# A change to a kernel

A Trainium2 kernel in raw Bass. Each change is traced through the code before it is run; then its result is given, and at the end why.

## The inputs

From the reference program:

~~~python
D_MODEL = 1024
BATCH = 1
SEQ = 512
DEPTH = 2
CTX_LEN = 256
GRID_W = 64
HEAD_DIM = 64
N_HEADS_A = (D_MODEL // 2) // HEAD_DIM
N_KV_A = N_HEADS_A // 4
GQA_GROUP = N_HEADS_A // N_KV_A
WINDOW = 128
BLOCK = 128
BAND = BLOCK + 2 * WINDOW
CONV_CH = D_MODEL // 4
CONV_W = 3
DIFF_DIM = 32
N_HEADS_C = (D_MODEL // 4) // (2 * DIFF_DIM)
N_EXPERTS = 16
EXPERT_FF = D_MODEL
CAPACITY_FACTOR = 2
ROPE_THETA = 10000.0
EPS = 1e-6
NEG_INF = -1e30
A_Q = N_HEADS_A * HEAD_DIM
A_KV = N_KV_A * HEAD_DIM
C_QK = N_HEADS_C * 2 * DIFF_DIM
C_V = N_HEADS_C * 2 * DIFF_DIM
PROJ_SPLITS = (A_Q, A_KV, A_KV, CONV_CH, CONV_CH, CONV_CH, C_QK, C_QK, C_V)
PROJ_DIM = A_Q + 2 * A_KV + 3 * CONV_CH + 2 * C_QK + C_V
MIX_DIM = A_Q + CONV_CH + C_V
kernel_name = 'hybrid_parallel_heads_ec_moe_dit'
_drawn_inputs = setup_inputs
def setup_inputs(seed: int = 0) -> dict:
    key = jax.random.key(seed)
    ks = jax.random.split(key, 20)
    D = D_MODEL
    f32 = jnp.float32
    def nrm(k, shape, s):
        return jax.random.normal(k, shape, f32) * s
    return {
        'x': nrm(ks[0], (BATCH, SEQ, D), 1.0),
        'c': nrm(ks[1], (BATCH, D), 1.0),
        'ctx': nrm(ks[2], (BATCH, CTX_LEN, D), 1.0),
        'c_ctx': nrm(ks[3], (D,), 1.0),
        'w_ada': nrm(ks[4], (DEPTH, D, 6 * D), 0.5 * D ** -0.5),
        'b_ada': nrm(ks[5], (DEPTH, 6 * D), 0.02),
        'norm1': 1.0 + nrm(ks[6], (DEPTH, D), 0.02),
        'norm2': 1.0 + nrm(ks[7], (DEPTH, D), 0.02),
        'w_in': nrm(ks[8], (DEPTH, D, PROJ_DIM), D ** -0.5),
        'w_out': nrm(ks[9], (DEPTH, MIX_DIM, D), MIX_DIM ** -0.5),
        'attn_sink': nrm(ks[10], (DEPTH, N_HEADS_A), 0.5),
        'conv_w': nrm(ks[11], (DEPTH, CONV_W, CONV_CH), CONV_W ** -0.5),
        'diff_lambda': nrm(ks[12], (DEPTH, 4, DIFF_DIM), 0.1),
        'diff_subln': 1.0 + nrm(ks[13], (DEPTH, 2 * DIFF_DIM), 0.02),
        'router': nrm(ks[14], (DEPTH, D, N_EXPERTS), D ** -0.5),
        'w_gate': nrm(ks[15], (DEPTH, N_EXPERTS, D, EXPERT_FF), D ** -0.5),
        'w_up': nrm(ks[16], (DEPTH, N_EXPERTS, D, EXPERT_FF), D ** -0.5),
        'w_down': nrm(ks[17], (DEPTH, N_EXPERTS, EXPERT_FF, D), EXPERT_FF ** -0.5),
        'norm_final': 1.0 + nrm(ks[18], (D,), 0.02),
    }
def setup_inputs(seed=0):
    import zlib
    import numpy as np
    out = dict(_drawn_inputs(seed))
    spreads = {}
    factors = {'norm1': 5.367,
     'norm2': 6.235,
     'attn_sink': 8.0,
     'diff_subln': 190.915,
     'norm_final': 23.819,
     'diff_lambda': 2.739}
    for name, (base, spread) in spreads.items():
        noise = np.random.default_rng([zlib.crc32(name.encode()), seed]).standard_normal(out[name].shape)
        drawn = base * np.exp(spread * noise) if base else spread * noise
        out[name] = __import__('jax').numpy.asarray(drawn.astype(out[name].dtype))
    for name, factor in factors.items():
        out[name] = (out[name] * factor).astype(out[name].dtype)
    return out
~~~

## The kernel

This version passes the check below. Parts that the changes do not touch are left out, as marked.

~~~python
import math
from contextlib import ExitStack
import numpy as np
import concourse.bass as bass
from concourse import mybir
F32 = mybir.dt.float32
F32R = mybir.dt.float32r
BF16 = mybir.dt.bfloat16
U32 = mybir.dt.uint32
ALU = mybir.AluOpType
ACT = mybir.ActivationFunctionType
AX_X = mybir.AxisListType.X
AX_XY = mybir.AxisListType.XY
P = 128
# ... lines 15 to 20 left out
HEAD = 64
DIFF = 32
CAPACITY_FACTOR = 2
# ... lines 24 to 33 left out
        for axis in ((pos // GRID_W).astype(np.float32), (pos % GRID_W).astype(np.float32)):
# ... lines 35 to 52 left out
def build_program(nc, x, ctx, w_ada, w_adat, w_ahead, c_rows, w_in, w_out, router, w_gate, w_up, w_down, norm_final, small_in, rope, numbers, out):
    DEPTH, D = w_adat.shape[0], x.shape[2]
# ... lines 55 to 57 left out
    SEQ, CTX = x.shape[1], ctx.shape[1]
    NX, NC = SEQ // P, CTX // P
    NB = NX + NC
    T = NB * P
    KD = D // P
    NE = router.shape[3]
    F = w_gate.shape[5]
    KF = F // P
    CAPX, CAPC = CAPACITY_FACTOR * SEQ // NE, CAPACITY_FACTOR * CTX // NE
# ... lines 67 to 76 left out
    def sb(name, shape, dt=F32):
        return es.enter_context(nc.sbuf_tensor(name, shape, dt))
    def sem(name):
        return es.enter_context(nc.semaphore(name))
# ... lines 81 to 86 left out
    BIG = 7680
# ... lines 88 to 115 left out
    PADX, PADC = SEQ + 2, CTX + 2
# ... lines 117 to 125 left out
    o_h = [area(BIG + 5120 + D * n, 8, P) for n in range(2)]
# ... lines 127 to 148 left out
    hTs = [area(BIG + 5120 + 16 * CAP, 6, P), area(MOE1 + 16 * CAPX, 4, P)]
    LATE = [SLOT * n for n in range(6)]
    EXTRA = [LATE, [BIG + 11536 + SLOT * n for n in range(4)] + LATE[0:4] + [BIG + 9488]]
    EARLY = [0, 4]
    assert DEPTH == 2
    ident = sb("ident", [P, P])
# ... lines 155 to 157 left out
    LISTS = 80
    sel = sb("sel", [P, NE])
# ... lines 160 to 165 left out
    sink_rest = arena[:, LAMBDAS:LAMBDAS + 16]
    sink_piece = arena[:, LAMBDAS + 16:LAMBDAS + 24].bitcast(BF16)
    cs = sb("cs", [P, KD, 32])
    modrow = sb("modrow", [P, 512])
    lgpart = [modrow[:, P * n:P * n + P] for n in range(2)]
# ... lines 171 to 176 stand in the diff
    nlam = sb("nlam", [P, DEPTH])
    sublc = sb("sublc", [P, DEPTH])
    stat = sb("stat", [P, 3, NB])
    smx = sb("smx", [P, 3, 8])
    rout = sb("rout", [P, DEPTH, KD, 2 * NE])
    aff = sb("aff", [P, NB, NE])
    affm = sb("affm", [P, 2, NB])
    afft = sb("afft", [P, 2, 96])
    vals = sb("vals", [LISTS, CAPX])
    idx = sb("idx", [LISTS, CAPX], U32)
    vpad = sb("vpad", [LISTS, P])
    ipad = sb("ipad", [LISTS, P])
    high = sb("high", [P, 2 * NE])
# ... lines 190 to 192 left out
    spread = sb("spread", [P, 4])
    gT = sb("gT", [P, 2, NE])
# ... lines 195 to 202 left out
    psum = es.enter_context(nc.psum_tensor("psum", [P, 4096], F32))
    def bank(b, n=512, off=0):
        return psum[:, b * 512 + off:b * 512 + off + n]
# ... lines 206 to 254 left out
    def long_place(l, m):
# ... lines 256 to 261 left out
        at = EXTRA[l][x]
# ... lines 263 to 281 left out
        before = sum(len(range(u % LONG_SLOTS, LONG_UNITS, LONG_SLOTS)) for j in range(l))
# ... lines 283 to 293 left out
    s_rout = sem("router_loaded")
# ... lines 295 to 303 left out
    s_norm = [sem("norm_scales1"), sem("norm_scales2")]
# ... lines 305 to 318 left out
    def dlink(e, ins):
        chains["d"] += 1
        ins.then_inc(dch, 1)
        e.wait_ge(dch, chains["d"])
# ... lines 323 to 330 left out
    def nq(l):
        return NB if l < DEPTH - 1 else NX
# ... lines 333 to 358 left out
    def scored(st, x):
        s0 = scores_at(st, x)
        if st.kind == "W":
            return psum[:, s0:s0 + st.width]
        return psum[:, s0:s0 + 1024].rearrange("p (h k) -> p h k", h=2)[:, :, 0:half_keys(st)]
# ... lines 364 to 370 left out
    SQUARES_AT, SQUARE_CHUNKS = 1, 4
    def square_columns(l, c):
        n = nq(l) * P // 2
        return c % 2, slice(c // 2 * n, c // 2 * n + n), n
# ... lines 375 to 380 stand in the diff
        for j in range(6):
            cuts = (0, 3, 6, 8) if l == DEPTH - 1 and j < 4 else (0, 4, 8)
            plan += [(j, "main", range(a, b)) for a, b in zip(cuts, cuts[1:])]
        if l < DEPTH - 1:
# ... lines 385 to 389 left out
    def ends(ks):
        return len(ks) > 0 and ks[-1] == KD - 1
    def conv_results(l, i):
        return sum(ends(ks) for _, _, ks in conv_plan(l)[:max(i, 0)])
    def reader_before(l, i):
        mine = set(ATT[l][i].pt)
        return max([st.pair + 1 for st in ATT[l][:i] if mine & set(st.pt)], default=0)
    def list_groups(l):
# ... lines 398 to 403 stand in the diff
        s |= dict.fromkeys("pa pb".split(), NB - 1)
        s |= dict.fromkeys("rope ropeb".split(), NX)
        s |= dict.fromkeys("qe qde x1 ort orc oxn ot od oa lp lc lg".split(), n)
        s |= dict.fromkeys("S nm exp".split(), 16 * n)
# ... lines 408 to 413 left out
        s |= dict.fromkeys("asub aexp aff aT pad rows ri".split(), len(list_groups(l)))
# ... lines 415 to 417 left out
        both = l < DEPTH - 1
# ... lines 419 to 445 left out
    def stream(b):
        return 0 if b < NX else 1
    def lam_init(l):
        return 0.8 - 0.6 * math.exp(-0.3 * l)
    def row_x(l, t):
        return held[t] if l == DEPTH - 1 else o_x[t % 3]
    def row_n(l, t):
        return h_n[t % 2] if l == DEPTH - 1 else o_n[t % 2]
# ... lines 454 to 496 left out
    def _(sp):
# ... lines 498 to 508 left out
        for l in range(DEPTH):
            base = where[("exp", l)]
            while n < base:
# ... lines 512 to 518 left out
                if n == where[("winD", l)]:
                    sp.wait_ge(free, spent(where[("winC", l, 0)] + LONG_SLOTS) - RING + 1)
                    if l == 0:
                        sp.dma_start(long_slot(l, LONG_SLOTS),
                                     c_rows.rearrange("(a s) k -> a s k", a=1).broadcast_to([P, 2, D])).then_inc(s_crow, 16)
                    else:
                        sp.wait_ge(s_crd, 16)
                        sp.dma_start(c_row(l, 0), silu_row[0:1, :].broadcast_to([P, D])).then_inc(s_crow, 16)
# ... lines 527 to 541 left out
            def load_long(which, expert, m0):
                for q in range(4):
# ... lines 544 to 549 left out
                    if m == RING + EARLY[l]:
                        sp.wait_ge(free, spent(where[("wout", l)]) + 4)
                        if l < DEPTH - 1:
                            sp.wait_ge(*LS[l]("gl", 16))
                            sp.wait_ge(*LS[l]("ot", nq(l)))
# ... lines 555 to 570 left out
        sp.dma_start(fgain, norm_final.rearrange("(a n) -> a n", a=1).broadcast_to([P, D])).then_inc(s_nf, 16)
# ... lines 572 to 576 left out
    def _(pool):
# ... lines 578 to 603 left out
        for l in range(DEPTH):
# ... lines 605 to 637 left out
            for t in range(3):
                pool.dma_start(row_x(l, t), rows(t)).then_inc(L[f"ox{t % 3}"], 16)
            if l == DEPTH - 1:
                pool.wait_ge(*L("ox0", 16))
                pool.dma_start(row_x(l, 3), rows(3)).then_inc(L["ox0"], 16)
            else:
                pool.wait_ge(s_crd, 16)
                pool.dma_start(ahead_c, silu_row.rearrange("(a s) k -> a s k", a=1).broadcast_to([P, 2, D])
# ... lines 646 to 648 left out
            for t in range(nq(l)):
                if l < DEPTH - 1:
                    pool.wait_ge(*L("x1", t + 1))
                    pool.dma_start(res[toks(t), :], o_x[t % 3]).then_inc(L[f"stx{t % 3}"], 16)
                pool.wait_ge(*L("oxn", t + 1))
                pool.dma_start(xnd[toks(t), :], row_n(l, t)).then_inc(L[f"stn{t % 2}"], 16)
                if l < DEPTH - 1:
                    for u in (2 * t + 1, 2 * t + 2):
                        if AHEAD_SLOTS <= u < AHEAD_UNITS:
# ... lines 658 to 663 stand in the diff
            for j in range(2):
                pool.wait_ge(*L(f"stn{j}", 16 * len(range(j, NX, 2))))
            n_tok = CAP if l < DEPTH - 1 else CAPX
            if l == DEPTH - 1:
                pool.wait_ge(*L("lg", nq(l)))
                pool.dma_start(modrow[:], numbers.broadcast_to([P, SEQ])).then_inc(s_num, 16)
            pool.wait_ge(*L("ri", 1))
            plink(pool, pool.tensor_copy(gidx[0:CAPX, :], iT[0:CAPX, 0:1]))
            halves_of = res.rearrange("t (h n) -> (t h) n", h=2)
            quarters_of = res.rearrange("t (j n) -> (t j) n", j=4)
            def gather():
                pool.indirect_dma_start(out=xg[l][0:n_tok, :], out_offset=None, in_=xnd,
                                        in_offset=bass.IndirectOffsetOnAxis(ap=gidx[0:n_tok, 0:1], axis=0)
                                        ).then_inc(L["gat"], 16)
            if l < DEPTH - 1:
                pool.indirect_dma_start(out=xg[l][0:CAPX, :], out_offset=None, in_=xnd[0:SEQ, :],
                                        in_offset=bass.IndirectOffsetOnAxis(ap=gidx[0:CAPX, 0:1], axis=0)
# ... lines 681 to 683 left out
                pool.wait_ge(*L("ri", 2))
                pool.indirect_dma_start(out=xg[l][CAPX:CAP, :], out_offset=None, in_=xnd,
                                        in_offset=bass.IndirectOffsetOnAxis(ap=cidx[:, 0:1], axis=0)
# ... lines 687 to 717 left out
            pool.dma_start(ahead_no, numbers[:, 0:AHEAD * P].broadcast_to([P, AHEAD * P])).then_inc(s_ahead_no, 16)
# ... lines 719 to 754 left out
    def _(act):
        act.dma_start(lamr, small_in[:, SMALL:SMALL + LAMBDAS]).then_inc(s_lamr, 16)
        act.wait_ge(s_const, 1)
        act.dma_start(rout[:, :, :, 0:NE], router).then_inc(s_rout, 16)
# ... lines 759 to 764 left out
        for l in range(DEPTH):
# ... lines 766 to 775 left out
            for i in range(NB + 2):
                if i < NB:
                    t, s = i, stream(i)
                    act.wait_ge(s_norm[0], l + 1)
                    act.wait_ge(*L("nt", t + 1))
                    for k in range(4, 8):
                        ins = act.activation(hT[:, k, toks(t)], bank(1, P, (k - 4) * P), ACT.Identity,
                                             bias=mod[:, l, k, s:s + 1], scale=acol[:, l, 0, k, s:s + 1])
# ... lines 784 to 789 left out
                if 1 <= i <= NB:
# ... lines 791 to 805 left out
                    act.activation(v_sb[:, t, :], bank(kb, P, P), ACT.Copy).then_inc(L["kvc"], 1)
                if i >= 2:
                    t = i - 2
                    if t < nq(l):
                        act.wait_ge(*L("ta", t + 1))
                        act.activation(qT[:, :, toks(t)], bank(6).rearrange("p (a m) -> p a m", a=4), ACT.Copy,
                                       scale=HEAD ** -0.5).then_inc(L["qe"], 1)
# ... lines 813 to 834 left out
            def exponent(st, x):
# ... lines 836 to 842 left out
                act.activation(p, scored(st, x), ACT.Exp,
                               bias=smx[:, 0, u % 8:u % 8 + 1], accum_out=smx[:, 1, u % 8:u % 8 + 1]
                               ).then_inc(L["exp"], 1)
            for i in range(len(steps) + 2):
                j, part, ks = conv_piece(l, i - 1)
                if ends(ks) and j < 2:
                    act.wait_ge(*conv_done(l, j, part))
                    at, n = (1, SEQ) if part == "main" else (PADX + 1, CTX)
                    act.activation(upad[:, j, at:at + n], bank(6, n), ACT.Copy).then_inc(L["ce"], 1)
# ... lines 852 to 854 left out
                if i >= 2:
# ... lines 856 to 859 left out
                    for x, buf in enumerate(st.pt):
                        at, n = turned_at(st, x), len(st.blocks)
                        ins = act.activation(PT[buf][:, 0:n, :],
                                             psum[:, at:at + n * P].rearrange("p (a m) -> p a m", a=n), ACT.Copy)
                    ins.then_inc(L["c4"], 1)
            act.wait_ge(*L("dss", SQUARE_CHUNKS))
            for c in range(SQUARE_CHUNKS):
                cc, cols, _ = square_columns(l, c)
                act.activation(sqd[:, cc, cols], sqd[:, cc, cols], ACT.Sqrt, bias=eps[:]).then_inc(L["drt"], 1)
            act.wait_ge(s_norm[1], l + 1)
            for t in range(nq(l)):
                s = stream(t)
                if t == NX:
                    act.wait_ge(*L("asub", 1))
                    act.activation(aff[:, 0:NX, :], aff[:, 0:NX, :], ACT.Exp).then_inc(L["aexp"], 1)
                    act.activation(rootx[:], eps[:], ACT.Sqrt)
                act.wait_ge(*L("x1", t + 1))
                if t >= 2:
                    act.wait_ge(*L("ot", t - 1))
                    act.wait_ge(*L(f"stn{t % 2}", 16 * (t // 2)))
# ... lines 880 to 896 stand in the diff
                act.activation(lgpart[t % 2], bank(7, P, P * (t % 2)), ACT.Copy).then_inc(L["lc"], 1)
            b0, b1 = list_groups(l)[-1][0:2]
            act.wait_ge(*L("asub", len(list_groups(l))))
            act.activation(aff[:, b0:b1, :], aff[:, b0:b1, :], ACT.Exp).then_inc(L["aexp"], 1)
# ... lines 901 to 905 left out
            act.activation(g2row[l][:, 0:n_col], psum[:, 0:n_col], ACT.Copy).then_inc(L["g2e"], 1)
# ... lines 907 to 909 left out
            def silu(e, units_done):
                act.wait_ge(free, units_done)
                act.activation(sg[l][:, 0:n_col], psum[:, 1024:1024 + n_col], ACT.Silu).then_inc(L["silu"], 1)
# ... lines 913 to 923 left out
    def _(pe):
        mm, tr = pe.matmul, pe.transpose
        pe.wait_ge(s_const, 1)
        pe.wait_ge(s_cs, 1)
        def ada_mm(gi, at=0):
# ... lines 929 to 955 left out
        for l in range(DEPTH):
            L = LS[l]
            last = l == DEPTH - 1
            for i in range(NB + 2):
# ... lines 960 to 989 left out
                if i >= 2:
# ... lines 991 to 1006 left out
                    tr(bank(kbank, P, P), rk[t % 2][:, P:2 * P], ident[:]).then_inc(L["ta"], 1)
# ... lines 1008 to 1100 left out
            def turn(st):
# ... lines 1102 to 1106 left out
                for x in range(len(st.pt)):
                    at = turned_at(st, x)
                    for m in range(len(st.blocks)):
                        ins = tr(psum[:, at + m * P:at + (m + 1) * P], prob[(2 * st.i + x) % NPROB][:, m * P:(m + 1) * P],
                                 ident[:])
                ins.then_inc(L["T"], 1)
            def values(st):
                pe.wait_ge(*L("c4", st.i + 1))
                if st.pair:
                    pe.wait_ge(*L("mix", st.pair))
                a0 = values_at(st)
                if square_chunk(l, st):
                    cc, cols, n = square_chunk(l, st)
                    pe.wait_ge(*L("dsq", (st.i - 4 * nq(l) - SQUARES_AT) // 2 + 1))
# ... lines 1121 to 1126 stand in the diff
                        if st.kind == "D":
                            v = vd_sb[:, kb, (st.n - 1 + x) * 64:(st.n + x) * 64]
                        else:
                            v = v_sb[:, kb, (st.n // 2) * 64:(st.n // 2) * 64 + 64]
                        ins = mm(psum[64 * x:64 * x + 64, a0:a0 + P], v, PT[bufs[x]][:, n, :], start=n == 0,
                                 stop=n == len(st.blocks) - 1)
                ins.then_inc(L["AV"], 1)
            def first_gates(r, ks):
                if ks[0] == 0:
                    pe.wait_ge(s_mod, l + 1)
                for k in ks:
                    ins = mm(bank(gates_at(r), P, k * P), mod[:, l, 16 + k, r:r + 1].broadcast_to([P, P]), ident[:],
                             start=True, stop=True)
                if ks[-1] == KD - 1:
# ... lines 1141 to 1164 left out
            def second_gates():
                pe.wait_ge(*L("x1", nq(l) - 1))
                for k in range(KD):
                    r0, c0 = 64 * (k // 4), (k % 4) * P
                    ins = mm(psum[r0:r0 + CAPX, c0:c0 + P], mod[:, l, 40 + k, 0:1].broadcast_to([P, CAPX]),
                             ident[:], start=True, stop=True)
                if not last:
                    for k in range(KD):
                        r0, c0 = 32 * (k // 2), 512 + (k % 2) * P
                        ins = mm(psum[r0:r0 + CAPC, c0:c0 + P], mod[:, l, 40 + k, 1:2].broadcast_to([P, CAPC]),
                                 ident[:], start=True, stop=True)
                ins.then_inc(L["gx"], 1)
            wo = where[("wout", l)]
            if l == 0:
                pe.wait_ge(s_rout, 16)
            def mixed_rows(t, ks):
                for k in ks:
                    if t == 0 and k % 2 == 0:
                        arrive(pe, wo + k // 2)
                    if k == 6 and t in (0, nq(l) // 2):
                        pe.wait_ge(*L("dnorm", 2 if t == 0 else SQUARE_CHUNKS))
                    for n in range(2):
                        ins = mm(bank(2 * (t % 2) + n), mixc(k)[:, toks(t)], slot(wo + k // 2, 2)[:, k % 2, n * 512:(n + 1) * 512],
                                 start=k == 0, stop=k == KD - 1)
                    if t == nq(l) - 1 and k % 2 == 1:
                        ins.then_inc(free, 1)
# ... lines 1191 to 1210 stand in the diff
                        ins = mm(psum[32 * j:32 * j + 32, 3584 + P * (t % 2):3584 + P * (t % 2) + P],
                                 rout[:, l, 4 * r + j, :], o_h[t % 2][:, 4 * r + j, :], start=r == 0, stop=r == 1)
                ins.then_inc(L["lp"], 1)
            def logits(t):
# ... lines 1215 to 1221 stand in the diff
                for b in range(2):
                    ins = tr(psum[0:rows, LISTS_AT + b * P:LISTS_AT + (b + 1) * P], afft[:, b, 0:rows], ident[:])
                ins.then_inc(L["aT"], 1)
# ... lines 1225 to 1233 stand in the diff
                    if i == 1:
# ... lines 1235 to 1260 stand in the diff
            else:
                turn_lists(1)
            pe.wait_ge(*L("ri", 1))
            pe.wait_ge(*L("g2e", 1))
            def turn_rows(e):
                pe.wait_ge(*L("gat", e * 16 + 16))
                rows, step = (CAPX, CAPX) if last else (CAP, P)
                for k in range(KD):
                    ins = tr(bank(0, rows, k * step), xg[l][0:rows, k * P:(k + 1) * P], ident[0:rows, 0:rows])
                ins.then_inc(L["xt"], 1)
            def product(e, m0, b, lhs, lhs_c, between=None):
                for q in range(4):
# ... lines 1273 to 1276 left out
                    for kk in range(2):
                        k = 2 * q + kk
                        w = weights[:, kk * D:(kk + 1) * D]
                        if last:
                            for n in range(2):
                                ins = mm(psum[64 * n:64 * n + 64, b * 512:(b + 1) * 512], lhs(k),
                                         w[:, n * 512:(n + 1) * 512], start=k == 0, stop=k == KD - 1)
                        else:
                            for n in range(2):
                                for g in range(2):
                                    r0 = 64 * n + 32 * g
# ... lines 1288 to 1308 left out
            def part_of(e, m0, b, lhs, latents, before=None):
                for q in range(4):
# ... lines 1311 to 1314 left out
                    for kk in range(2):
                        k = 2 * q + kk
                        w = weights[:, kk * D:(kk + 1) * D]
                        for j in range(4):
                            r0, n, g = 32 * j, j // 2, j % 2
# ... lines 1320 to 1333 left out
            if last:
                mm(bank(0, NE), ident[:], sel[:], start=True, stop=True).then_inc(L["sa"], 1)
# ... lines 1336 to 1338 left out
            else:
# ... lines 1340 to 1343 left out
                pe.wait_ge(*L("x1", nq(l)))
# ... lines 1345 to 1348 left out
                pe.wait_ge(*L("ri", 2))
# ... lines 1350 to 1429 left out
    def _(dve):
        tt, ts, stt = dve.tensor_tensor, dve.tensor_scalar, dve.scalar_tensor_tensor
# ... lines 1432 to 1444 left out
        for row in (0, 32, 64):
# ... lines 1446 to 1454 left out
        dve.tensor_reduce(lam2[:].rearrange("p l j -> p (l j)"), lamp[:].rearrange("p l j d -> p (l j) d"),
                          axis=AX_X, op=ALU.add).then_inc(s_lamx, 1)
# ... lines 1457 to 1465 left out
        def ada_col(gi, b=1):
# ... lines 1467 to 1470 left out
            tt(mod[:, l, 4 * g:4 * g + 4, :], modsum[:],
               bcol[:, l, 4 * g:4 * g + 4].unsqueeze(2).broadcast_to([P, 4, 2]), ALU.add).then_inc(s_col, 1)
# ... lines 1473 to 1475 left out
        def norm_scales(l, which, n):
            c0, n0 = (8, 32)[which], 16 + 16 * which + 8 * l
            stt(acol[:, l, which, :, 0:n], mod[:, l, c0:c0 + 8, 0:n], 1.0,
                pack[:, n0:n0 + 8].unsqueeze(2).broadcast_to([P, 8, n]), ALU.add, ALU.mult).then_inc(s_norm[which], 1)
        def long_sums(l, first, count):
            n = long_streams(l)
            for o in range(first, first + count):
# ... lines 1483 to 1491 left out
                stt(products[:, o % 3, :], long_slot(l, u % LONG_SLOTS)[:, j, :], 1.0, c_row(l, s), ALU.mult, ALU.mult,
                    accum_out=mod[:, l, LONG_CHUNK + c, s:s + 1]).then_inc(long_sum, 1)
            if count and first + count == LONG_CHUNKS * n:
                dve.wait_ge(*long_summed(l, LONG_UNITS))
                m = mod[:, l, LONG_CHUNK:, 0:n]
                tt(m, m, bcol[:, l, LONG_CHUNK:].unsqueeze(2).broadcast_to([P, LONG_CHUNKS, n]), ALU.add).then_inc(s_mod, 1)
                dve.wait_ge(s_mod, l + 1)
                norm_scales(l, 1, n)
        def ahead_sums(u):
            if u == 0:
                dve.wait_ge(s_ahead_c, 16)
            dve.wait_ge(ahead_landed[u % AHEAD_SLOTS], 16 * (u // AHEAD_SLOTS + 1))
            for o in range(4 * u, 4 * u + 4):
                c, s = divmod(o, 2)
                if o >= 2:
                    dve.wait_ge(ahead_sum, o - 1)
                stt(ahead_p[u == AHEAD_UNITS - 1][:, o % 2, :], ahead_w[u % AHEAD_SLOTS][:, c % 2, :], 1.0, ahead_c[:, s, :], ALU.mult, ALU.mult,
                    accum_out=mod[:, 1, c, s:s + 1]).then_inc(ahead_sum, 1)
            if u == AHEAD_UNITS - 1:
                dve.wait_ge(ahead_sum, 4 * AHEAD_UNITS)
                m = mod[:, 1, 0:2 * AHEAD_UNITS, :]
                tt(m, m, bcol[:, 1, 0:2 * AHEAD_UNITS].unsqueeze(2).broadcast_to([P, 2 * AHEAD_UNITS, 2]), ALU.add
                   ).then_inc(s_ahead_mod, 1)
                dve.wait_ge(s_ahead_mod, 1)
                norm_scales(1, 0, 2)
        def normed(l, t):
# ... lines 1518 to 1522 left out
            ts(n_n[t % 2], n_x[t % 3], stat[:, 2, t:t + 1], None, ALU.mult).then_inc(L["xn"], 1)
# ... lines 1524 to 1528 left out
        dve.wait_ge(s_norm[0], 1)
# ... lines 1530 to 1539 left out
        for l in range(DEPTH):
# ... lines 1541 to 1583 left out
            for i in range(NB + 1):
                long_sums(l, sum(LONG_A[l]) + sum(LONG_D[l][:i]), LONG_D[l][i])
                if i < NX:
# ... lines 1587 to 1594 left out
                    dlink(dve, tt(rq[t % 2].rearrange("p (g d) -> p g d", d=DIFF),
                                  bank(2 + t % 2).rearrange("p (g d) -> p g d", d=DIFF),
                                  C.unsqueeze(1).broadcast_to([P, 16, DIFF]), ALU.mult))
                    tt(rq[t % 2], rq[t % 2], rtmp, ALU.add).then_inc(L["ropeb"], 1)
                if i >= 1:
                    t = i - 1
                    dve.wait_ge(*L("tb", t + 1))
                    h, at = key_place(t)
                    heads = kd[HEAD * h:HEAD * h + HEAD, :, at:at + P].rearrange("p (a x) m -> p x a m", x=2)
                    for x in range(2):
                        ins = dve.tensor_copy(heads[:, x], psum[HEAD * x:HEAD * x + HEAD, 3584:3840]
# ... lines 1606 to 1609 left out
            steps = ATT[l]
            def maximum(st, x):
                u = 2 * st.i + x
                dve.wait_ge(*L("S", u + 1))
                dve.tensor_reduce(smx[:, 0, u % 8:u % 8 + 1], scored(st, x), axis=AX_X if st.kind == "W" else AX_XY, op=ALU.max,
# ... lines 1615 to 1623 stand in the diff
                dve.tensor_copy((dout[:, st.n // 2, :] if st.kind == "D" else mixc(st.n))[:, toks(st.b)],
                                psum[:, a0:a0 + P]).then_inc(L["mix"], 1)
            def strips(part):
                return [(0, 0, SEQ)] * (part == "main") + [(SEQ, PADX, CTX)] * (part == "ctx")
            def convolved(j, part):
                tile, cc = j // 2, j % 2
                dve.wait_ge(*conv_done(l, j, part))
                for c0, p0, n in strips(part):
                    if tile == 1:
                        r = upad[:, cc, p0 + 1:p0 + 1 + n]
                        ins = tt(r, r, bank(6, n), ALU.mult)
                    else:
                        r = convo[:, cc, c0:c0 + n]
                        ins = tt(r, r, bank(6, n), ALU.mult)
                ins.then_inc(L["ce"], 1)
            def taps(j, part, i):
# ... lines 1640 to 1642 left out
                for c0, p0, n in strips(part):
                    r = convo[:, cc, c0:c0 + n]
                    dlink(dve, ts(r, upad[:, cc, p0:p0 + n], w[0], None, ALU.mult))
                    dlink(dve, stt(r, upad[:, cc, p0 + 1:p0 + 1 + n], w[1], r, ALU.mult, ALU.add))
                    dlink(dve, stt(r, upad[:, cc, p0 + 2:p0 + 2 + n], w[2], r, ALU.mult, ALU.add))
            for i in range(len(steps) + 4):
# ... lines 1649 to 1653 left out
                if 1 <= i <= len(steps):
# ... lines 1655 to 1660 left out
                    if st.kind == "D":
                        r = smx[:, 2, u + 1:u + 2]
                        tt(r, r, nlam[:, l:l + 1], ALU.mult).then_inc(L["rl"], 1)
                    else:
                        ts(p0, p0, smx[:, 2, u:u + 1], None, ALU.mult)
                        ts(p1, p1, smx[:, 2, u + 1:u + 2], None, ALU.mult).then_inc(L["scaled"], 1)
# ... lines 1667 to 1669 left out
                if 1 <= i <= len(steps) and steps[i - 1].kind == "D":
                    st = steps[i - 1]
                    u = 2 * st.i % 8
                    p0, p1 = weights(st)
                    dve.wait_ge(*L("rl", st.i + 1))
                    dve.wait_ge(*L("first", st.i + 1))
                    stt(p0, p1, smx[:, 2, u + 1:u + 2], p0, ALU.mult, ALU.add).then_inc(L["scaled"], 1)
                if i >= 3 and i - 3 < len(steps) and steps[i - 3].closes and steps[i - 3].kind == "D":
# ... lines 1678 to 1683 stand in the diff
                cc, cols, _ = square_columns(l, c)
                dve.wait_ge(*L("drt", c + 1))
                dlink(dve, dve.reciprocal(sqd[:, cc, cols], sqd[:, cc, cols]))
                stt(hT[:, 6 + cc, cols], dout[:, cc, cols], sublc[:, l:l + 1], sqd[:, cc, cols], ALU.mult, ALU.mult
                    ).then_inc(L["dnorm"], 1)
            if not last:
                dve.wait_ge(*L("dnorm", SQUARE_CHUNKS))
                dve.tensor_copy(g1row[1], bank(gates_at(1), D)).then_inc(L["gxe"], 1)
            def per_block(col, b0, b1):
                return affm[:, col, b0:b1].unsqueeze(2).broadcast_to([P, b1 - b0, NE])
            def shifted(g):
# ... lines 1695 to 1702 stand in the diff
                dlink(dve, dve.tensor_reduce(affm[:, 0, b0:b1], aff[:, b0:b1, :], axis=AX_X, op=ALU.add))
                dlink(dve, dve.reciprocal(affm[:, 1, b0:b1], affm[:, 0, b0:b1]))
                for b in range(b0, b1, 2):
                    ins = tt(afft[:, :, 16 * b:16 * b + NE], aff[:, b:b + 2, :],
                             affm[:, 1, b:b + 2].unsqueeze(2).broadcast_to([P, 2, NE]), ALU.mult)
                ins.then_inc(L["aff"], 1)
# ... lines 1709 to 1711 left out
            def lists_in(g):
                rows = list_rows(g)
                dve.wait_ge(*L("aT", g + 1))
                ins = dve.tensor_copy(work[l][rows, 0:2 * P], psum[rows, LISTS_AT:LISTS_AT + 2 * P])
                if g == 0:
                    ins.then_inc(L["li"], 1)
                    dve.wait_ge(*L("li", 1))
                else:
                    dlink(dve, ins)
            def best_eight(g, r):
                rows = list_rows(g)
                wk = work[l][rows, 0:2 * P]
                v8, i8 = vals[rows, 8 * r:8 * r + 8], idx[rows, 8 * r:8 * r + 8]
                dlink(dve, dve.max(v8, wk))
                dlink(dve, dve.max_index(i8, v8, wk))
                if 8 * r + 8 < list_groups(l)[g][3]:
                    dlink(dve, dve.match_replace(wk, v8, wk, -1.0))
            def copies(ap, n):
                return ap.unsqueeze(1).broadcast_to([NE, P // n, n])
            def slots_out(g):
                for pad, lists in ((vpad, vals), (ipad, idx)):
                    if g == 0:
                        dve.tensor_copy(pad[0:NE, :].rearrange("p (h c) -> p h c", h=2), copies(lists[0:NE, :], CAPX))
                        ins = ts(pad[32:48, :].rearrange("p (h c) -> p h c", h=2), copies(lists[32:48, ::-1], CAPX),
                                 float(2 * P) if pad is ipad else 0.0, None, ALU.add)
                    else:
# ... lines 1738 to 1754 stand in the diff
                dve.wait_ge(*L("rows", 2))
                ts(cidx[:], ctx_i[0:CAPC, 0:1], float(SEQ), None, ALU.add)
                ts(iT[CAPX:CAP, :], ctx_i[CAPX:CAP, :], float(SEQ), None, ALU.add).then_inc(L["ri"], 1)
                dve.tensor_copy(gT[:, 1, :], ctx_v)
                ts(jT[:, 1, :], ctx_i, spread[:, 2:3], spread[:, 3:4], ALU.mult, ALU.add)
                dve.wait_ge(*L("ri", 2))
            n_col = 512 if last else 768
            dve.wait_ge(*L("gxe", 1 if last else 2))
# ... lines 1763 to 1805 stand in the diff
                lists_in(0)
# ... lines 1807 to 1813 stand in the diff
            parts = [(0, 0, CAPX)] if last else [(0, 0, CAPX), (1, CAPX, CAP)]
            turned = psum[:, 0:512 if last else 1024].rearrange("p (k m) -> p k m", k=8)
            def rows_in(e, par):
                dve.wait_ge(*L("xt", e + 1))
                for s, a, b in parts:
                    ins = tt(xs[l][par][:, :, a:b], turned[:, :, a:b],
                             acol[:, l, 1, :, s:s + 1].broadcast_to([P, 8, b - a]), ALU.mult)
                ins.then_inc(L["xm"], 1)
                dve.wait_ge(*L("xm", e + 1))
                for s, a, b in parts:
                    ins = tt(xs[l][par][:, :, a:b], xs[l][par][:, :, a:b],
                             mod[:, l, 24:32, s:s + 1].broadcast_to([P, 8, b - a]), ALU.add)
                ins.then_inc(L["xs"], 1)
            def gated(e, units_done):
# ... lines 1828 to 1831 left out
                tt(hrow[l][:, 0:n_col], psum[:, 2048:2048 + n_col], sg[l][:, 0:n_col], ALU.mult).then_inc(L["he"], 1)
            def hidden_out(e, to=hTs[l]):
                dve.wait_ge(*L("th", e + 1))
                dve.tensor_copy(to[:, 0:n_col // P, :], psum[:, 0:n_col].rearrange("p (f m) -> p f m", m=P)
                                ).then_inc(L["hs"], 1)
            def rows_out(e, units_done):
# ... lines 1838 to 1844 left out
                dve.tensor_copy(gcur[:, 0:n_set], gT[:, 0:n_set, e] if isinstance(e, int)
                                else gT[:, 0:n_set, bass.ds(e, 1)]).then_inc(L["gc"], 1)
# ... lines 1847 to 1868 left out
            def first_latents():
# ... lines 1870 to 1872 left out
                tt(c0, c0, mod[:, l, 24:32, 0:1].broadcast_to([P, 8, CAPX]), ALU.add).then_inc(L["xsl"], 1)
            def first_context():
# ... lines 1875 to 1879 left out
                tt(c1, c1, mod[:, l, 24:32, 1:2].broadcast_to([P, 8, CAPC]), ALU.add).then_inc(L["xs"], 1)
# ... lines 1881 to 1911 left out
            else:
# ... lines 1913 to 1915 left out
                tt(hrow[l][:, 0:512], psum[:, 2048:2560], sg[l][:, 0:512], ALU.mult).then_inc(L["xsl"], 1)
                dve.wait_ge(free, unit_no(l, e, UP + 4))
                tt(hrow[l][:, 512:768], psum[:, 2560:2816], sg[l][:, 512:768], ALU.mult).then_inc(L["he"], 1)
                dve.wait_ge(*L("xtl", 3))
                dve.tensor_copy(hTs[l][:, 0:4, :], psum[:, 0:512].rearrange("p (f m) -> p f m", m=P)).then_inc(L["xsl"], 1)
# ... lines 1921 to 1930 left out
            dve.tensor_copy(gcur[:, 0:n_set], gT[:, 0:n_set, e]).then_inc(L["gc"], 1)
            dve.wait_ge(*L("gc", e + 1))
            dve.wait_ge(last_lat, 1)
            stt(yg[l][:, 0:512], bank(6), gcur[:, 0:1], g2row[l][:, 0:512], ALU.mult, ALU.mult).then_inc(lat_yg, 1)
            for t in range(AHEAD):
                dve.wait_ge(ahead_mm, t + 1)
                dve.wait_ge(*rows_landed(l + 1, t))
                tt(n_x[t], n_x[t], bank(2 + 2 * t, D), ALU.add).then_inc(ahead_x, 1)
# ... lines 1939 to 1951 left out
        for t in range(NX):
# ... lines 1953 to 1957 left out
            stt(held[t], held[t], stat[:, 2, t:t + 1], fgain, ALU.mult, ALU.mult).then_inc(f_out, 1)
# ... lines 1959 to 1991 left out
~~~

## The check

Each version is built for the chip and then run in the instruction-level simulator with its race detector on. The run must end, and the outputs must be finite and agree with the reference within bounds. A version can fail by a data race, a semaphore race, a deadlock, NaN or inf, wrong values, a read of memory that it has not written, or a refusal by the build. The simulator fills memory that was never written with NaN and refuses most reads of bytes that still belong to an earlier tile.

## Change 1, to the kernel above

~~~diff
--- before.py
+++ after.py
@@ -171,6 +171,10 @@
     modsum = sb("modsum", [P, 4, 2])
     mod = sb("mod", [P, DEPTH, 48, 2])
     acol = sb("acol", [P, DEPTH, 2, KD, 2])
+    base_row = cs[:, 0, :].rearrange("p (s e) -> p s e", s=2)
+    sel_ctx = cs[:, 1, 0:NE]
+    shift_prod = cs[:, 2:6, :].rearrange("p a b -> p (a b)").rearrange("p (k e) -> p k e", k=KD)
+    shift_part = cs[:, 6, :]
     lamr = arena[:, 0:LAMBDAS]
     lamp = sb("lamp", [P, DEPTH, 2, DIFF])
     lam2 = sb("lam2", [P, DEPTH, 2])
@@ -375,6 +379,9 @@
     def square_chunk(l, st):
         c = st.i - 4 * nq(l) - SQUARES_AT
         return square_columns(l, c) if st.kind == "W" and 0 <= c < SQUARE_CHUNKS else None
+    SHIFT_MADE, SHIFT_SPREAD = 2, 3
+    def shift_columns(l):
+        return NE if l == DEPTH - 1 else 2 * NE
     ATT = [attention(l) for l in range(DEPTH)]
     def conv_plan(l):
         plan = []
@@ -398,6 +405,10 @@
         latents = (0, NX, (0, 32), CAPX)
         return [latents, (NX, NB, (64,), CAPC)] if l < DEPTH - 1 else [latents]
     LISTS_AT = 3840
+    def across_at(l, r0):
+        if r0 == 64:
+            return 5 * 512
+        return (3 - r0 // 32) * 512 if l == DEPTH - 1 else LISTS_AT + 2 * r0
     def signals(l):
         n = nq(l)
         s = dict.fromkeys("xn rt nt hd ha kvc ta ke vdc tb kde".split(), NB)
@@ -658,6 +669,7 @@
                             load_ahead(u)
                 if l < DEPTH - 1 and t + 3 < nq(l):
                     pool.wait_ge(*L(f"stx{t % 3}", 16 * (t // 3 + 1)))
+                    pool.wait_ge(*L("ot", t + 1))
                     pool.dma_start(o_x[t % 3], rows(t + 3)).then_inc(L[f"ox{t % 3}"], 16)
             for j in range(3 if l < DEPTH - 1 else 0):
                 pool.wait_ge(*L(f"stx{j}", 16 * len(range(j, nq(l), 3))))
@@ -880,17 +892,14 @@
                 alink(act, act.activation(row_n(l, t), row_x(l, t), ACT.Square, accum_out=stat[:, 0, t:t + 1]))
                 act.activation(stat[:, 1, t:t + 1], stat[:, 0, t:t + 1], ACT.Sqrt, bias=eps[:], scale=1.0 / D
                                ).then_inc(L["ort"], 1)
+                act.wait_ge(*L("ot", t + 1))
+                if t >= 2:
+                    act.wait_ge(*L("lg", t - 1))
+                act.activation(o_h[t % 2][:, 4:8, :], bank(5).rearrange("p (k m) -> p k m", m=P), ACT.Copy).then_inc(L["oa"], 1)
                 act.wait_ge(*L("orc", t + 1))
                 act.activation(row_n(l, t), row_x(l, t), ACT.Copy, scale=stat[:, 2, t:t + 1]).then_inc(L["oxn"], 1)
                 if t == nq(l) - 1:
                     act.activation(rootx[:], eps[:], ACT.Exp)
-                act.wait_ge(*L("ot", t + 1))
-                if t >= 2:
-                    act.wait_ge(*L("lg", t - 1))
-                for k in range(4, 8):
-                    ins = act.activation(o_h[t % 2][:, k, :], bank(5, P, (k - 4) * P), ACT.Identity,
-                                         bias=mod[:, l, 24 + k, s:s + 1], scale=acol[:, l, 1, k, s:s + 1])
-                ins.then_inc(L["oa"], 1)
                 act.wait_ge(*L("lp", t + 1))
                 if t >= 2:
                     act.wait_ge(*L("lg", t - 1))
@@ -1121,6 +1130,10 @@
                     for h in range(2):
                         mm(psum[64 * h:64 * h + 64, a0 + P:a0 + P + n], halves[:, h:h + 1].broadcast_to([P, HEAD]),
                            sqd[:, cc, cols], start=True, stop=True)
+                if st.i == SHIFT_SPREAD:
+                    n = shift_columns(l)
+                    mm(psum[:, a0 + 256:a0 + 256 + n], spread[:, 0:1].broadcast_to([P, P]), shift_part[:, 0:n], start=True,
+                       stop=True)
                 bufs = st.pt if st.kind == "W" else steps[st.i - 1].pt + st.pt
                 for n, kb in enumerate(st.blocks):
                     for x in range(2):
@@ -1191,20 +1204,22 @@
                 if t < nq(l) - 1 and ks[-1] == KD - 1:
                     ins.then_inc(L["po"], 1)
             def turned_rows(t):
-                pe.wait_ge(*L("oxn", t + 1))
+                pe.wait_ge(*L("x1", t + 1))
                 if t == 0:
                     pe.wait_ge(*L("gxe", 1 if last else 2))
                 else:
                     pe.wait_ge(*L("od", t))
                     pe.wait_ge(*L("oa", t))
                 for k in range(KD):
-                    ins = tr(bank(4, P, k * P), row_n(l, t)[:, k * P:(k + 1) * P], ident[:])
+                    ins = tr(bank(4, P, k * P), row_x(l, t)[:, k * P:(k + 1) * P], ident[:])
                 ins.then_inc(L["ot"], 1)
             def logit_parts(t):
                 if t == 0:
                     pe.wait_ge(*L("gxe", 1 if last else 2))
                 if t == NX:
                     pe.wait_ge(*L("li", 1))
+                if t == NX + 1:
+                    pe.wait_ge(*L("ri", 1))
                 for r in range(2):
                     pe.wait_ge(*L("oa" if r else "od", t + 1))
                     for j in range(4):
@@ -1215,7 +1230,7 @@
                 pe.wait_ge(*L("lc", t + 1))
                 if t == NX:
                     pe.wait_ge(*L("asub", 1))
-                mm(bank(6, NE, t * NE), lgpart[t % 2], sel[:], start=True, stop=True).then_inc(L["lg"], 1)
+                mm(bank(6, NE, t * NE), lgpart[t % 2], sel[:] if t < NX else sel_ctx, start=True, stop=True).then_inc(L["lg"], 1)
             def turn_lists(g):
                 rows = list_groups(l)[g][2][-1] + NE
                 pe.wait_ge(*L("aff", g + 1))
@@ -1225,9 +1240,9 @@
             def slots_across(g):
                 pe.wait_ge(*L("pad", g + 1))
                 for r0 in list_groups(l)[g][2]:
-                    b, off = (5, 0) if r0 == 64 else (3 - r0 // 32, 0)
-                    mm(bank(b, NE, off), vpad[r0:r0 + NE, :], sel[r0:r0 + NE, :], start=True, stop=True)
-                    ins = mm(bank(b, NE, off + NE), ipad[r0:r0 + NE, :], sel[r0:r0 + NE, :], start=True, stop=True)
+                    at = across_at(l, r0)
+                    mm(psum[:, at:at + NE], vpad[r0:r0 + NE, :], sel[r0:r0 + NE, :], start=True, stop=True)
+                    ins = mm(psum[:, at + NE:at + 2 * NE], ipad[r0:r0 + NE, :], sel[r0:r0 + NE, :], start=True, stop=True)
                 ins.then_inc(L["rows"], 1)
             for i in range(nq(l) + 1):
                 if i < nq(l):
@@ -1235,26 +1250,25 @@
                         pe.wait_ge(*L("gxe", 1))
                     if i >= 2:
                         pe.wait_ge(*L("x1", i - 1))
-                    if i == NX + 1:
-                        mixed_rows(i, range(0, 3))
-                        turn_lists(0)
-                        mixed_rows(i, range(3, 4))
-                    else:
-                        mixed_rows(i, range(0, 4))
+                    mixed_rows(i, range(0, 2))
                 else:
                     second_gates()
+                if i == NX + 2:
+                    slots_across(0)
                 if i >= 1:
                     turned_rows(i - 1)
-                if i == NX + 2:
-                    slots_across(0)
+                if i == NX + 1:
+                    turn_lists(0)
+                if i < nq(l):
+                    mixed_rows(i, range(2, 4))
+                if i >= 1:
+                    logit_parts(i - 1)
                 if i < nq(l):
                     mixed_rows(i, range(4, 6))
                 if i >= 1:
-                    logit_parts(i - 1)
+                    logits(i - 1)
                 if i < nq(l):
                     mixed_rows(i, range(6, 8))
-                if i >= 1:
-                    logits(i - 1)
             if last:
                 turn_lists(0)
                 slots_across(0)
@@ -1615,9 +1629,24 @@
                                   negate=True).then_inc(L["nm"], 1)
             def weights(st):
                 return [prob[(2 * st.i + x) % NPROB][:, 0:st.keys] for x in range(2)]
+            def router_made():
+                dve.wait_ge(s_rout, 16)
+                dve.wait_ge(s_norm[1], l + 1)
+                plain = rout[:, l, :, 0:NE]
+                for s in range(1 if last else 2):
+                    dlink(dve, tt(shift_prod, plain, mod[:, l, 24:32, s:s + 1].broadcast_to([P, KD, NE]), ALU.mult))
+                    dlink(dve, dve.tensor_reduce(shift_part[:, NE * s:NE * s + NE], shift_prod.rearrange("p k e -> p e k"),
+                                                 axis=AX_X, op=ALU.add))
+                if not last:
+                    dve.tensor_reduce(sel_ctx, ident[:].rearrange("p (j e) -> p e j", j=4)[:, NE:2 * NE, :], axis=AX_X, op=ALU.add)
+                    dlink(dve, tt(rout[:, l, :, NE:2 * NE], plain, acol[:, l, 1, :, 1:2].broadcast_to([P, KD, NE]), ALU.mult))
+                dlink(dve, tt(plain, plain, acol[:, l, 1, :, 0:1].broadcast_to([P, KD, NE]), ALU.mult))
             def mixed(st):
                 dve.wait_ge(*L("AV", st.pair + 1))
                 a0 = values_at(st)
+                if st.i == SHIFT_SPREAD:
+                    n = shift_columns(l)
+                    ts(cs[:, 0, 0:n], psum[:, a0 + 256:a0 + 256 + n], 0.5, None, ALU.mult)
                 if square_chunk(l, st):
                     cc, cols, n = square_chunk(l, st)
                     dve.tensor_copy(sqd[:, cc, cols], psum[:, a0 + P:a0 + P + n]).then_inc(L["dss"], 1)
@@ -1678,6 +1707,8 @@
                     mixed(steps[i - 3])
                 if ends(ks) and j // 2 == 1:
                     taps(j, part, i - 1)
+                if i == SHIFT_MADE:
+                    router_made()
             dve.wait_ge(*L("gx", 1 if last else 2))
             dve.tensor_copy(g1row[0], bank(gates_at(0), D)).then_inc(L["gxe"], 1)
             for c in range(SQUARE_CHUNKS):
@@ -1695,8 +1726,11 @@
                 b0, b1 = list_groups(l)[g][0:2]
                 lgt = bank(6, (b1 - b0) * NE, b0 * NE).rearrange("p (b e) -> p b e", e=NE)
                 dve.wait_ge(*L("lg", b1))
-                dlink(dve, dve.tensor_reduce(affm[:, 0, b0:b1], lgt, axis=AX_X, op=ALU.max))
-                tt(aff[:, b0:b1, :], lgt, per_block(0, b0, b1), ALU.subtract).then_inc(L["asub"], 1)
+                for t in range(b0, b1):
+                    ins = stt(aff[:, t, :], lgt[:, t - b0, :], stat[:, 2, t:t + 1], base_row[:, stream(t), :], ALU.mult, ALU.add)
+                dlink(dve, ins)
+                dlink(dve, dve.tensor_reduce(affm[:, 0, b0:b1], aff[:, b0:b1, :], axis=AX_X, op=ALU.max))
+                tt(aff[:, b0:b1, :], aff[:, b0:b1, :], per_block(0, b0, b1), ALU.subtract).then_inc(L["asub"], 1)
             def affinities(g):
                 b0, b1 = list_groups(l)[g][0:2]
                 dve.wait_ge(*L("aexp", g + 1))
@@ -1738,17 +1772,17 @@
                         ins = dve.tensor_copy(pad[64:80, :].rearrange("p (h c) -> p h c", h=4),
                                               copies(lists[64:80, 0:CAPC], CAPC))
                 ins.then_inc(L["pad"], 1)
-            low_v, low_i = [bank(3, NE, n * NE) for n in (0, 1)]
+            low_v, low_i = [psum[:, across_at(l, 0) + n * NE:across_at(l, 0) + n * NE + NE] for n in (0, 1)]
             ctx_v, ctx_i = [bank(5, NE, n * NE) for n in (0, 1)]
             def latents_merged():
                 dve.wait_ge(*L("rows", 1))
-                dlink(dve, dve.tensor_copy(high[:], bank(2, 2 * NE)))
+                dlink(dve, dve.tensor_copy(high[:], psum[:, across_at(l, 32):across_at(l, 32) + 2 * NE]))
                 tt(first[:], low_v, high[:, 0:NE], ALU.is_ge)
                 dlink(dve, tt(apart[:], low_i, high[:, NE:2 * NE], ALU.subtract))
                 dlink(dve, tt(apart[:], apart[:], first[:], ALU.mult))
+                tt(gT[:, 0, :], low_v, high[:, 0:NE], ALU.max)
                 dlink(dve, tt(token[:], high[:, NE:2 * NE], apart[:], ALU.add))
                 dve.tensor_copy(iT[0:CAPX, :], token[0:CAPX, :]).then_inc(L["ri"], 1)
-                tt(gT[:, 0, :], low_v, high[:, 0:NE], ALU.max)
                 ts(jT[:, 0, :], token[:], spread[:, 0:1], spread[:, 1:2], ALU.mult, ALU.add)
                 dve.wait_ge(*L("ri", 1))
             def context_placed():
@@ -1763,43 +1797,35 @@
             dve.wait_ge(*L("dnorm", SQUARE_CHUNKS))
             for t in range(nq(l)):
                 s = stream(t)
+                if t == NX:
+                    shifted(0)
                 dve.wait_ge(*done_o(l, t))
                 dve.wait_ge(*L(f"ox{t % 3}", 16 * (t // 3 + 1)))
                 if last and t >= 2:
                     dve.wait_ge(*L("ot", t - 1))
                     dve.wait_ge(*L(f"stn{t % 2}", 16 * (t // 2)))
-                if t == NX:
-                    shifted(0)
                 part = row_n(l, t) if last else o_t
                 dlink(dve, tt(part, bank(2 * (t % 2), D), g1row[s], ALU.mult))
+                if t == NX + 1:
+                    latents_merged()
                 tt(row_x(l, t), row_x(l, t), part, ALU.add).then_inc(L["x1"], 1)
                 if t == NX:
                     affinities(0)
-                if t == NX + 1:
-                    best_eight(0, 5)
                 dve.wait_ge(*L("ort", t + 1))
                 dve.reciprocal(stat[:, 2, t:t + 1], stat[:, 1, t:t + 1]).then_inc(L["orc"], 1)
-                if not last and 1 <= t < NX:
-                    ahead_sums(2 * t - 1)
-                if t == NX:
-                    lists_in(0)
-                    best_eight(0, 0)
-                if t == NX + 1:
-                    best_eight(0, 6)
-                    best_eight(0, 7)
-                    slots_out(0)
                 dve.wait_ge(*L("ot", t + 1))
                 if t >= 2:
                     dve.wait_ge(*L("lg", t - 1))
-                for k in range(4):
-                    ins = ts(o_h[t % 2][:, k, :], bank(4, P, k * P), acol[:, l, 1, k, s:s + 1],
-                             mod[:, l, 24 + k, s:s + 1], ALU.mult, ALU.add)
-                ins.then_inc(L["od"], 1)
+                dve.tensor_copy(o_h[t % 2][:, 0:4, :], bank(4).rearrange("p (k m) -> p k m", m=P)).then_inc(L["od"], 1)
                 if not last and t < NX:
+                    if t >= 1:
+                        ahead_sums(2 * t - 1)
                     ahead_sums(2 * t)
                 if t == NX:
-                    for r in range(1, 5):
+                    lists_in(0)
+                    for r in range(CAPX // 8):
                         best_eight(0, r)
+                    slots_out(0)
             if last:
                 shifted(0)
                 affinities(0)
@@ -1807,7 +1833,7 @@
                 for r in range(CAPX // 8):
                     best_eight(0, r)
                 slots_out(0)
-            latents_merged()
+                latents_merged()
             n_set = 2
             if last:
                 dve.tensor_copy(gT[:, 1, :], token[:])
~~~

### Trace

1. The hunks, in order.
   - `base_row`, `sel_ctx`, `shift_prod` and `shift_part` become views of `cs`.
   - `SHIFT_MADE` and `SHIFT_SPREAD` are new constants, and `shift_columns` is a new function.
   - `across_at` places the list slots in PSUM.
   - Pool waits `ot` before it refills `o_x`.
   - ACT copies bank 5 raw into `o_h[..4:8]` and does so before `oxn`.
   - PE adds a matmul at `a0+256`.
   - `turned_rows` reads `row_x` after `x1`, and `logit_parts` waits `ri` 1 at t=5.
   - Context logits use `sel_ctx`, and the PE loop is reordered.
   - DVE gains `router_made`, a write of `base_row`, new `shifted` arithmetic, an earlier `latents_merged`, and the list search gathered at t=NX.

2. View shapes. `cs` is [P,8,32].
   - `base_row` is 32 = 2x16 elements.
   - `shift_prod` is 4x32 = 128 = 8x16.
   - `shift_part` is 32 and `sel_ctx` is 16.
   - The ranges are disjoint, and the dtype is F32 by the default of `sb`.
   - The last readers of the old `cs` (`ada_mm`) stand in omitted lines. Printed code gives the later `mod` chunks to `long_sums` and `ahead_sums`, which read `c_row` and `ahead_c`, not `cs`.

3. Algebra. The old logit was sum(R·(x·r·a + b)). The new one is r·sum(x·a·R) + sum(b·R).
   - `router_made` forms b·R from `plain` before scaling it, writes a_ctx·R into columns 16:32, then overwrites `plain`.
   - `sel_ctx[p,e]` sums `ident[p,32j+16+e]` over j, so it is one exactly at p%32 = 16+e. That is where `psum[32j:32j+32]` holds the context columns.
   - The spread matmul multiplies by `spread[:,0]` and the copy by 0.5, so `spread[:,0]` must be 2 everywhere. Its setup is left out. `jT = token*spread0+spread1` over 128 partitions with CAPX = 64 addresses two halves (`halves_of`), which fits 2 on every partition.

4. Does `router_made` race or block?
   - It waits `s_rout` and `s_norm[1]`. `norm_scales(l,1,n)` is issued by DVE itself when `long_sums` finishes. The printed calls index `LONG_D[l][i]` inside the projection loop, before attention, so no self-wait shows.
   - RAW on `shift_prod`, `shift_part` and `plain` is linked by `dlink`. The unlinked `sel_ctx` reduce precedes a linked instruction in the same queue.

5. Is `shift_part` ready for PE at step 3? `values` waits `c4` 4, from `T` 4, from `scaled` for step 3, which DVE issues at loop i=4. `router_made` ran at i=2. Closed.
   - The PSUM range a0+256..a0+288 is read by DVE after `AV` and before the `mix` increment that PE waits for reuse.
   - Square chunks begin at step 4·nq+1, so they do not meet step 3.
   - `values_at` is omitted, so the bank itself is not visible.

6. PE loop in layer 0, nq = 6.
   - At i=1, `mixed_rows(1,0:2)` runs, then `turned_rows(0)` waits `x1` 1. DVE t=0 gives that after PE finished i=0.
   - At i=3, `turned_rows(2)` waits `x1` 3, `od` 2 and `oa` 2. `logit_parts(2)` waits `od` 3 and `oa` 3, both of which need only `ot` 3, `ort` 3 and `lg` 1. `logits(2)` waits `lc` 3. ACT reaches it after `orc` 3, `oxn` and `lp` 3. No cycle.

7. At i=5, DVE t=4 begins with `shifted(0)`, waiting `lg` 4 from PE i=4.
   - ACT exponentiates after `asub` 1. DVE gives `x1` 5, then `aff` 1.
   - PE does `turned_rows(4)`, then `turn_lists(0)`. DVE passes `ot` 5, issues `od` 5, then `lists_in(0)` gets `aT` 1 and issues `li`. PE `logit_parts(4)` waits `li` 1. Closed.
   - Bank 7 has no ACT reader at the transpose, since `logits(3)` waited `lc` 4.

8. At i=6, `second_gates` needs `x1` 5. `slots_across(0)` needs `pad` 1, which comes at the end of DVE t=4.
   - DVE t=5 needs `rows` 1 in `latents_merged` before `x1` 6, and PE waits for `x1` 6 only in the following `turned_rows(5)`. The order is sound.
   - Banks 2 and 3 still hold row block 5, which explains moving the slots to 3840 and 3904.

9. Bank 7 afterwards. `latents_merged` reads both slots, the `gT` maximum included, before `ri`. `logit_parts(5)` waits `ri` 1. `turn_lists(1)` waits `aff` 2. The PE/DVE pairs are ordered. ACT finished `lc` 5 before `logits(4)`, hence before the slot matmuls.

10. Row tiles. `vpad[0:16]` and `vpad[32:48]` are K=16 operands in different row groups, and their outputs now share bank 7, where banks 3 and 2 were used before. The Trainium skill (PSUM) says that two TensorE writes from different row tiles into one bank and quadrant can collide on the chip. The columns are disjoint and both instructions sit on one engine's queue. The skill also says (TensorE) that matmuls start and end in program order, which does not lift that warning. Whether the check models this PE-against-PE case is not shown, so this remains an open risk.

11. `o_x` lifetime. Pool waits `stx`, `oxn` and now `ot` t+1 before loading `rows(t+3)`, so PE's transposes of `o_x` are covered.
    - ACT issues `oa` after `ot` and before `oxn`, so `oxn` 6 also implies that PE finished its reads.
    - The latents' gather runs after Pool has seen `oxn` 6, although `ri` 1 is earlier now. Could `xg` overlap `o_h[1]`, still read by `logit_parts(5)`? The old order also released `ri` without `lp` 6, so that read gained no new exposure. `od` 6 did lose its ordering. It writes the same `o_h[1]`, so the same layout argument covers it; the address of `xg` is omitted.

12. `shifted` inputs. `stat[:,2,t]` is written at `orc`. The wait `lg` b1 descends from `lc`, which ACT issues after `orc`, so this same-engine read has a semaphore chain. `aff` is linked before the max reduce. PE `logits(4)` waits `asub` 1 before rewriting bank 6, and `asub` follows all bank 6 reads. Each `stt` takes one PSUM tensor, so the operands are legal.

13. `ahead_sums(2t-1)` moves after `od`. Unit 2t is loaded at Pool's t-1 after `oxn` t, which does not depend on these sums at t. The order 1,2,3,... is kept.

14. Last layer. `across_at` returns banks 3 and 2 as before, `latents_merged` follows `slots_out(0)`, `held[t]` is not refilled, and `base_row[:,0]` takes 16 columns. `sel_ctx` is unused there.

15. Weighing. Waits, lifetimes and algebra close. The riskiest new access is the pair of slot matmuls in bank 7. Against DVE they are closed by `pe.wait_ge(*L("pad", g + 1))` before and `pe.wait_ge(*L("ri", 1))` after; across row tiles only PE program order stands. A pass is the likelier forecast, with a bank conflict as the main alternative.

Verdict before the run: it passes the check (chance of passing: 66 in 100).

### Result

The version failed with a data race.

~~~text
PsumBankConflict: PSUM bank conflict (core 0): PE WRITE(psum) and the earlier PE WRITE(psum) both use PSUM bank 7, partitions 0-31, and nothing orders them: the earlier instruction is PE instruction #1630 and engine PE is only synchronized with PE instructions through #1603. PSUM collision: two Tensor Engine matmuls from different row tiles (stationary operands at SBUF partitions 0 and 32, tiling mode 32x128) write the same PSUM bank quadrant (partitions 0-127 and 0-127) without ordering. The PE array runs different row tiles of one tiling mode concurrently; on trn2 this is NRT error 1004 (PSUM_COLLISION) at 4 or more fp32 columns per matmul and silently wrong sums at 1-2 columns.
Prior Instruction I-4566 :  PE Matmult out=[dt.float32@psum_set+3856:[[4096, 128], [1, 16]]] in=[dt.float32@sel_set:[[16, 16], [1, 16]], dt.float32@ipad_set:[[128, 16], [1, 128]]] start_tensor_calc=True stop_tensor_calc=True tile_size=(32, 128) tile_position=(0, 0) 
Current Instruction I-4567 :  PE Matmult out=[dt.float32@psum_set+3904:[[4096, 128], [1, 16]]] in=[dt.float32@sel_set+512:[[16, 16], [1, 16]], dt.float32@vpad_set+4096:[[128, 16], [1, 128]]] start_tensor_calc=True stop_tensor_calc=True tile_size=(32, 128) tile_position=(32, 0) 
~~~

## Trying a fix

Step 10 found it: I-4566 is the `ipad[0:16]` product at 3856, I-4567 the `vpad[32:48]` product at 3904, row tiles 0 and 32 in bank 7. Separate banks are needed; bank 6 has free columns past 96 and stays untouched until `ri` 1.

~~~diff
--- before.py
+++ after.py
@@ -409,5 +409,5 @@
         if r0 == 64:
             return 5 * 512
-        return (3 - r0 // 32) * 512 if l == DEPTH - 1 else LISTS_AT + 2 * r0
+        return (3 - r0 // 32) * 512 if l == DEPTH - 1 else (7 - r0 // 32) * 512 + 2 * P
     def signals(l):
         n = nq(l)
~~~

Layer 0 now places row tile 0 at 3840 and row tile 32 at 3328 to 3359 in bank 6, clear of logits columns 0 to 95. `logits(4)` precedes the slots in PE order; `logit_parts(5)` waits `ri` 1, after the copy into `high`, so `logits(5)` cannot meet that read. Bits cleared by `start=True` leave the logits' data. The main risk is a fault hidden behind the first, such as `xg` over `o_h[1]` or in the last layer. Chance of passing: 80 in 100.

The patched version passed the check.

The pass confirms that separate banks remove the conflict, and that no second fault showed in this check; the patched version was not run on a chip. The patch cures the fault: the row tiles no longer share a bank, and no order is added. It gives up only the placing of both slots in bank 7. Separate banks were not the only mend: a PE wait in `slots_across(0)` for the completion of the r0 = 0 products, before those of r0 = 32, would also do.

## Why change 1 failed

The Trainium skill (PSUM) decides the case: different row tiles may not write one bank and quadrant at once, and neither disjoint columns nor one queue lifts that. Before the change, `(3 - r0 // 32)` kept the two slots in banks 3 and 2, and the last layer still does. A chip would be harmed too: the skill reports an error at four or more columns per matmul, and `NE` is 16.

The trace in hindsight. Step 10 found the hazard with the right bank and row groups, then left it as "an open risk" because it was not shown whether the check models the case. The check runs with a race detector on, and no wait stands between the two writes, so the finding should have decided the forecast.

Step 15 is false where it says "Waits, lifetimes and algebra close": no wait stands between the two row tiles' writes, and it ranked that conflict below a pass. Step 9 checked bank 7 only for PE against DVE and ACT.

Step 11 closed the lost `od` 6 ordering with "the same layout argument", which no printed address supports. The patched version keeps that order of `ri` and `od`; its pass shows no simulator fault there and settles nothing about the chip.

To carry over. When a change moves outputs of matmuls with K below 128 into one PSUM bank and quadrant, compare the start partitions of their stationary operands: different row tiles of one tiling mode need different banks or quadrants, or a wait or an explicit drain between them, whatever the columns and queue order.
